# A change to a kernel

A Trainium2 kernel in Tile for eight cores. Each change is traced through the code before it is run; then its result is given, and at the end why.

## The inputs

From the reference program:

~~~python
D_MODEL = 1024
BATCH = 1
SEQ = 256
DEPTH = 2
ROPE_THETA = 10000.0
NORM_EPS = 1e-6
Q_BLOCK = 128
A_HEADS = 8
A_NOPE = 64
A_ROPE = 32
A_KV_RANK = 128
A_V_DIM = 64
A_SCALE = (A_NOPE + A_ROPE) ** -0.5
IDX_HEADS = 8
IDX_DIM = 64
TOPK_MAX = 256
B_HEADS = 4
B_QK_DIM = 64
B_V_DIM = 2 * B_QK_DIM
C_HEADS = 16
C_GROUPS = 4
C_HPG = C_HEADS // C_GROUPS
C_DIM = 64
CMP_LEN = 32
CMP_STRIDE = 16
CMP_HIDDEN = 128
SEL_BLOCK = 64
SEL_TOPN = 16
WINDOW = 512
C_Q_BLOCK = 16
D_FF = -(-8 * D_MODEL // (3 * 256)) * 256
EVEN_SPLITS = [A_HEADS * A_NOPE, A_HEADS * A_ROPE, A_KV_RANK, A_ROPE, IDX_HEADS * IDX_DIM, IDX_DIM, IDX_HEADS,
               B_HEADS * 2 * B_QK_DIM, B_HEADS * 2 * B_QK_DIM, B_HEADS * B_V_DIM]
EVEN_IN = sum(EVEN_SPLITS)
ODD_SPLITS = [C_HEADS * C_DIM] + [C_GROUPS * C_DIM] * 6 + [C_HEADS * 3]
ODD_IN = sum(ODD_SPLITS)
kernel_name = 'hybrid_dsa_diff_nsa_trunk'
_drawn_inputs = setup_float32
def setup_float32(seed: int = 0) -> dict:
    key = jax.random.key(0)
    k = jax.random.split(key, 19)
    n_even = (DEPTH + 1) // 2
    n_odd = DEPTH // 2
    out_gain = (2 * DEPTH) ** -0.5
    return {
        'x': jax.random.normal(k[0], (BATCH, SEQ, D_MODEL), jnp.float32),
        'norm_mix': _gain(k[1], (DEPTH, D_MODEL)),
        'norm_ffn': _gain(k[2], (DEPTH, D_MODEL)),
        'norm_final': _gain(k[3], (D_MODEL,)),
        'ev_w_in': _w(k[4], (n_even, D_MODEL, EVEN_IN), D_MODEL),
        'ev_kv_gain': _gain(k[5], (n_even, A_KV_RANK)),
        'ev_w_uk': _w(k[6], (n_even, A_HEADS, A_NOPE, A_KV_RANK), A_KV_RANK),
        'ev_w_uv': _w(k[7], (n_even, A_HEADS, A_KV_RANK, A_V_DIM), A_KV_RANK),
        'ev_lambda': 0.1 * jax.random.normal(k[8], (n_even, 4, B_QK_DIM), jnp.float32),
        'ev_subln': _gain(k[9], (n_even, B_V_DIM)),
        'ev_w_out': _w(k[10], (n_even, D_MODEL, D_MODEL), D_MODEL, out_gain),
        'od_w_in': _w(k[11], (n_odd, D_MODEL, ODD_IN), D_MODEL),
        'od_cmp_pe': 0.1 * jax.random.normal(k[12], (n_odd, 2, CMP_LEN, C_DIM), jnp.float32),
        'od_cmp_w1': _w(k[13], (n_odd, 2, CMP_LEN * C_DIM, CMP_HIDDEN), CMP_LEN * C_DIM),
        'od_cmp_w2': _w(k[14], (n_odd, 2, CMP_HIDDEN, C_DIM), CMP_HIDDEN),
        'od_w_out': _w(k[15], (n_odd, D_MODEL, D_MODEL), D_MODEL, out_gain),
        'ffn_w_gate': _w(k[16], (DEPTH, D_MODEL, D_FF), D_MODEL),
        'ffn_w_up': _w(k[17], (DEPTH, D_MODEL, D_FF), D_MODEL),
        'ffn_w_down': _w(k[18], (DEPTH, D_FF, D_MODEL), D_FF, out_gain),
    }
def setup_float32(seed=0):
    import zlib
    import numpy as np
    out = dict(_drawn_inputs(seed))
    spreads = {}
    factors = {'norm_mix': 3.728,
     'norm_ffn': 4.942,
     'norm_final': 9.046,
     'ev_kv_gain': 8.0,
     'ev_subln': 8.0,
     'od_cmp_pe': 14.114}
    for name, (base, spread) in spreads.items():
        noise = np.random.default_rng([zlib.crc32(name.encode()), seed]).standard_normal(out[name].shape)
        drawn = base * np.exp(spread * noise) if base else spread * noise
        out[name] = __import__('jax').numpy.asarray(drawn.astype(out[name].dtype))
    for name, factor in factors.items():
        out[name] = (out[name] * factor).astype(out[name].dtype)
    return out
def setup_inputs():
    return {k: jnp.asarray(v).astype(jnp.bfloat16) for k, v in setup_float32(0).items()}
~~~

## The kernel

This version passes the check below. Parts that the changes do not touch are left out, as marked.

~~~python
import math
import ml_dtypes
import numpy as np
from concourse import bass, mybir
from concourse.masks import make_identity
F32 = mybir.dt.float32
BF = mybir.dt.bfloat16
ALU = mybir.AluOpType
ACTF = mybir.ActivationFunctionType
AX = mybir.AxisListType
G8 = [list(range(8))]
NEG = -1.0e30
EPS = 1e-6
FCH = ((0, 128), (128, 128), (256, 96))
def input_shard_spec():
    c8 = ("core_a", "core_b", "hbm")
    return {
        "ffn_w_gate": (None, None, c8),
        "ffn_w_up": (None, None, c8),
        "ffn_w_down": (None, c8, None),
        "ev_w_out": (None, None, c8),
        "od_w_out": (None, None, c8),
    }
def _rope_tab(d):
    inv = (10000.0 ** (-np.arange(0, d, 2, dtype=np.float32) / np.float32(d))).astype(np.float32)
    ang = (np.arange(256, dtype=np.float32)[:, None] * inv[None, :]).astype(np.float32)
    c, s = np.cos(ang), np.sin(ang)
    return np.concatenate([c, c, -s, s], axis=1).astype(np.float32)
def _tables():
    bf = ml_dtypes.bfloat16
    p = np.arange(128)
    r64, r32 = _rope_tab(64), _rope_tab(32)
    rt = np.concatenate([r64, r32], 1).reshape(2, 128, 192).transpose(1, 0, 2).reshape(128, 384)
    esel = (p[:, None] % 32 == np.arange(32)[None, :]).astype(np.float32)
    iwm = np.zeros((128, 2, 8), np.float32)
    for r in range(2):
        iwm[p, r, r * 4 + p // 32] = 1.0
    t = (np.arange(2)[None, :] * 128 + p[:, None])
    valid = (t >= 31).astype(np.float32)
    cend = np.arange(16) * 16 + 31
    cmpb = np.where(cend[None, None, :] <= t[:, :, None], 0.0, NEG).astype(np.float32)
    cmpb[:, :, 15] = NEG
    static = np.concatenate([rt, esel, iwm.reshape(128, 16), valid, cmpb.reshape(128, 32)], 1).astype(np.float32)
    tri = np.where(p[None, :] <= p[:, None], 0.0, NEG)
    r4 = np.zeros((128, 128), np.float32)
    r4[np.arange(128) % 32, np.arange(128)] = 1.0
    r4[32:] = 0
    sbf = np.concatenate([tri, r4, cmpb.reshape(128, 32)], 1).astype(bf)
    full = np.where(np.arange(256)[None, :] <= np.arange(256)[:, None], 0.0, NEG)
    percore = np.zeros((8, 128, 512), np.float32)
    percorebf = np.zeros((8, 128, 512), bf)
    for c in range(8):
        sel = np.zeros((2, 128, 128), np.float32)
        tt, base = c // 4, (c % 4) * 32
        sel[tt, base + np.arange(128) % 32, np.arange(128)] = 1.0
        percore[c, :, :256] = sel.transpose(1, 0, 2).reshape(128, 256)
        percore[c, :32, 256:] = full[c * 32:(c + 1) * 32]
        percorebf[c, :, :256] = full[(c % 2) * 128:(c % 2) * 128 + 128].astype(bf)
        percorebf[c, :32, 256:] = full[c * 32:(c + 1) * 32].astype(bf)
    return static, sbf, percore, percorebf
def kernel(tc, ins, outs):
    nc = tc.nc
    out = outs[0]
    V, S, G, PE, SY = nc.vector, nc.scalar, nc.gpsimd, nc.tensor, nc.sync
    static, sbf, percore, percorebf = _tables()
    d_static = nc.inline_tensor(static, name="t_static")
    d_sbf = nc.inline_tensor(sbf, name="t_sbf")
    d_pc = nc.inline_tensor(percore, name="t_percore")
    d_pcb = nc.inline_tensor(percorebf, name="t_percorebf")
    with tc.sbuf_pool(name="sb", bufs=1) as pool, \
# ... lines 71 to 74 left out
        def sb(shape, dt, name, tag=None, bufs=1):
            if tag is None:
                return pool.tile(shape, dt, name=name)
            return pool.tile(shape, dt, name=name, tag=tag, bufs=bufs)
        def pm(shape, name, dt=F32):
            cnt[0] += 1
            return pmm.tile(shape, dt, name=f"{name}{cnt[0]}", tag="mm")
        def pt(shape, name, dt):
            cnt[0] += 1
            return ptr.tile(shape, dt, name=f"{name}{cnt[0]}", tag="tr")
        def mm(o, l, r, start=True, stop=True):
            PE.matmul(o, l, r, start=start, stop=stop, skip_group_check=True)
        def allgather(dst, src, pattern="R p f -> S p R f"):
            with tc.collective(replica_groups=G8, shared_outs=[dst], sems=1) as cc:
                (recv,) = cc.sems
                inc = cc.remote_dma_broadcast_einops(dst, src, remote_sem=recv, repeat=pattern)
                cc.wait_inc(recv, inc, acquire=[dst])
        def alltoall(dst, src, pattern="R p S f -> S p R f"):
            with tc.collective(replica_groups=G8, shared_outs=[dst], sems=1) as cc:
                (recv,) = cc.sems
                inc = cc.remote_dma_broadcast_einops(dst, src, remote_sem=recv, rearrange=pattern)
                cc.wait_inc(recv, inc, acquire=[dst])
        x_tok = sb([128, 2, 1024], BF, "x_tok")
        xr = ins["x"][0].rearrange("(t p) f -> p t f", p=128)
        SY.dma_start(out=x_tok[:, 0, :], in_=xr[:, 0, :])
        gl = sb([32, 128], BF, "gl")
        SY.dma_start(out=gl[0:16, :], in_=ins["norm_mix"].rearrange("l (k p) -> (l k) p", p=128))
        SY.dma_start(out=gl[16:32, :], in_=ins["norm_ffn"].rearrange("l (k p) -> (l k) p", p=128))
        SY.dma_start(out=x_tok[:, 1, :], in_=xr[:, 1, :])
        pid = SY.partition_id()
        hb = pid // 2
        wev = ins["ev_w_in"][0].rearrange("(k p) n -> p k n", p=128)
        O_IQ, O_IK = 928, 1440
        wI = sb([128, 8, 136], BF, "wI")
        SY.dma_start(out=wI[:, :, 0:64], in_=wev[:, :, bass.ds(pid * 64 + O_IQ, 64)])
        SY.dma_start(out=wI[:, :, 64:136], in_=wev[:, :, O_IK:O_IK + 72])
        tab = sb([128, 466], F32, "tab")
        SY.dma_start(out=tab[:], in_=d_static[:, :])
        wA = sb([128, 8, 256], BF, "wA")
        SY.dma_start(out=wA[:, :, 0:64], in_=wev[:, :, bass.ds(pid * 64, 64)])
        SY.dma_start(out=wA[:, :, 64:96], in_=wev[:, :, bass.ds(pid * 32 + 512, 32)])
        SY.dma_start(out=wA[:, :, 96:256], in_=wev[:, :, 768:928])
        pcf = sb([128, 512], F32, "pcf")
        SY.dma_start(out=pcf[:], in_=d_pc[bass.ds(pid, 1), :, :].rearrange("a p f -> p (a f)"))
        sbt = sb([128, 288], BF, "sbt")
        SY.dma_start(out=sbt[:], in_=d_sbf[:, :])
        pcb = sb([128, 512], BF, "pcb")
        SY.dma_start(out=pcb[:], in_=d_pcb[bass.ds(pid, 1), :, :].rearrange("a p f -> p (a f)"))
        wukb = sb([64, 8, 128], BF, "wukb")
        SY.dma_start(out=wukb[:], in_=ins["ev_w_uk"][0].rearrange("h d c -> d h c"))
        kvg = sb([128, 128], BF, "kvg")
        SY.dma_start(out=kvg[:], in_=ins["ev_kv_gain"][0:1, :].to_broadcast([128, 128]))
        wB = sb([128, 8, 384], BF, "wB")
        for i, o in enumerate((1512, 2024, 2536)):
            SY.dma_start(out=wB[:, :, i * 128:(i + 1) * 128], in_=wev[:, :, bass.ds(hb * 128 + o, 128)])
        wuv = sb([128, 8, 64], BF, "wuv")
        SY.dma_start(out=wuv[:], in_=ins["ev_w_uv"][0].rearrange("h c d -> c h d"))
        slg = sb([128, 128], BF, "slg")
        SY.dma_start(out=slg[:], in_=ins["ev_subln"][0:1, :].to_broadcast([128, 128]))
        lamb = sb([128, 256], BF, "lamb")
        SY.dma_start(out=lamb[:], in_=ins["ev_lambda"].rearrange("a i d -> a (i d)").to_broadcast([128, 256]))
        xoc = sb([128, 2, 128], BF, "xoc")
        SY.dma_start(out=xoc[:], in_=xr[:, :, bass.ds(pid * 128, 128)])
        wo0 = sb([128, 8, 128], BF, "wo0")
        SY.dma_start(out=wo0[:], in_=ins["ev_w_out"][0].rearrange("(k p) n -> p k n", p=128))
        def load_ffn(l):
            wg = sb([128, 8, 352], BF, f"wg{l}")
            SY.dma_start(out=wg[:], in_=ins["ffn_w_gate"][l].rearrange("(k p) n -> p k n", p=128))
            wu = sb([128, 8, 352], BF, f"wu{l}")
            SY.dma_start(out=wu[:], in_=ins["ffn_w_up"][l].rearrange("(k p) n -> p k n", p=128))
            wd = sb([128, 3, 1024], BF, f"wd{l}")
            SY.dma_start(out=wd[:, 0:2, :], in_=ins["ffn_w_down"][l, 0:256, :].rearrange("(k p) n -> p k n", p=128))
            SY.dma_start(out=wd[0:96, 2, :], in_=ins["ffn_w_down"][l, 256:352, :])
            return wg, wu, wd
# ... lines 149 to 151 left out
        SY.dma_start(out=w1[:, :, 0:128], in_=wod[:, :, bass.ds(pid * 128, 128)])
        for dst, o in ((128, 1536), (192, 2048), (256, 1024), (320, 1792), (384, 2304), (448, 1280)):
            SY.dma_start(out=w1[:, :, dst:dst + 64], in_=wod[:, :, bass.ds(hb * 64 + o, 64)])
        SY.dma_start(out=w1[:, :, 512:518], in_=wod[:, :, bass.ds(pid * 6 + 2560, 6)])
        cw1 = sb([128, 2, 16, 128], BF, "cw1")
        SY.dma_start(out=cw1[:, 0], in_=ins["od_cmp_w1"][0, 0].rearrange("(l p) e -> p l e", p=128))
        SY.dma_start(out=cw1[:, 1], in_=ins["od_cmp_w1"][0, 1].rearrange("(l p) e -> p l e", p=128))
        cw2 = sb([128, 2, 64], BF, "cw2")
        SY.dma_start(out=cw2[:], in_=ins["od_cmp_w2"][0].rearrange("i e d -> e i d"))
        pel = sb([32, 128], BF, "pel")
        SY.dma_start(out=pel[:], in_=ins["od_cmp_pe"][0].rearrange("i (l m) d -> (i l) (m d)", m=2))
        wo1 = sb([128, 8, 128], BF, "wo1")
        SY.dma_start(out=wo1[:], in_=ins["od_w_out"][0].rearrange("(k p) n -> p k n", p=128))
        ffw1 = load_ffn(1)
        gfin = sb([128, 1024], BF, "gfin")
        SY.dma_start(out=gfin[:], in_=ins["norm_final"][:].unsqueeze(0).to_broadcast([128, 1024]))
        idb = sb([128, 128], BF, "idb")
        make_identity(nc, idb[:])
        idf = sb([128, 128], F32, "idf")
        make_identity(nc, idf[:])
        mhalf = sb([128, 2], F32, "mhalf")
        G.memset(mhalf[:], -0.5)
        onesb = sb([128, 1], BF, "onesb")
        G.memset(onesb[:], 1.0)
        ropet = tab[:, 0:384].rearrange("p (t c) -> p t c", t=2)
        cos64, sin64 = ropet[:, :, 0:64], ropet[:, :, 64:128]
        cos32, sin32 = ropet[:, :, 128:160], ropet[:, :, 160:192]
        esel = tab[:, 384:416]
        iwm = tab[:, 416:432].rearrange("p (r h) -> p r h", r=2)
        valid = tab[:, 432:434]
        trib = sbt[:, 0:128]
        r4b = sbt[0:32, 128:256]
        cmpb = sbt[:, 256:288].rearrange("p (t n) -> p t n", t=2)
        selc = pcf[:, 0:256].rearrange("p (t n) -> p t n", t=2)
        cown = pcf[0:32, 256:512]
        cbh = pcb[:, 0:256]
        cownb = pcb[0:32, 256:512]
        def rsqrt_col(dst, ss, n, w=2):
            tmp = pool.tile([128, w], F32, name=f"rs{cnt[0]}")
            cnt[0] += 1
            V.tensor_scalar(tmp[:], ss, 1.0 / n, EPS, ALU.mult, ALU.add)
            G.tensor_tensor(dst, tmp[:], mhalf[:, 0:w], ALU.pow)
        pgT = pt([128, 32], "pgT", BF)
        PE.transpose(pgT[:], gl[:], idb[0:32, 0:32])
        gT = sb([128, 32], F32, "gT")
        V.tensor_copy(gT[:], pgT[:])
        xhi = sb([128, 8, 256], BF, "xhi")
        xlo = sb([128, 8, 256], BF, "xlo")
        for k in range(8):
            px = pt([128, 256], "px", BF)
            for t in range(2):
                PE.transpose(px[:, t * 128:(t + 1) * 128], x_tok[:, t, k * 128:(k + 1) * 128], idb[:])
            S.activation(xhi[:, k, :], px[:], ACTF.Copy, scale=gT[:, k:k + 1])
            V.scalar_tensor_tensor(xlo[:, k, :], px[:], gT[:, k:k + 1], xhi[:, k, :], ALU.mult, ALU.subtract)
        ssx = sb([128, 2], F32, "ssx")
        junk = sb([128, 1024], BF, "junk")
        for t in range(2):
            S.activation(junk[:], x_tok[:, t, :], ACTF.Square, accum_out=ssx[:, t:t + 1])
        rx = sb([128, 2], F32, "rx")
        rsqrt_col(rx[:], ssx[:], 1024.0)
        def proj_hilo(w, n, name):
            ps = [pm([128, n], name) for _ in range(2)]
            for k in range(8):
                for t in range(2):
                    mm(ps[t][:], xhi[:, k, t * 128:(t + 1) * 128], w[:, k, :], start=(k == 0), stop=False)
                    mm(ps[t][:], xlo[:, k, t * 128:(t + 1) * 128], w[:, k, :], start=False, stop=(k == 7))
            return ps
        def rope(dst, src, c, s, h, t1, eng):
            eng.tensor_tensor(t1, src, c, ALU.mult)
            eng.tensor_tensor(dst[:, :, 0:h], src[:, :, h:2 * h], s[:, :, 0:h], ALU.mult)
            eng.tensor_tensor(dst[:, :, h:2 * h], src[:, :, 0:h], s[:, :, h:2 * h], ALU.mult)
            eng.tensor_tensor(dst, dst, t1, ALU.add)
        pI = proj_hilo(wI, 136, "pI")
        yI = sb([128, 2, 136], F32, "yI")
        yIr = sb([128, 2, 128], F32, "yIr")
        tI = sb([128, 2, 128], F32, "tI")
        for t in range(2):
            S.activation(yI[:, t, :], pI[t][:], ACTF.Copy, scale=rx[:, t:t + 1])
            rope(yIr[:, t].rearrange("p (w d) -> p w d", w=2), yI[:, t, 0:128].rearrange("p (w d) -> p w d", w=2),
                 cos64[:, t:t + 1, :].to_broadcast([128, 2, 64]), sin64[:, t:t + 1, :].to_broadcast([128, 2, 64]), 32,
                 tI[:, t].rearrange("p (w d) -> p w d", w=2), V)
        piq = pt([64, 256], "piq", F32)
        for t in range(2):
            PE.transpose(piq[:, t * 128:(t + 1) * 128], yIr[:, t, 0:64], idf[:])
        sendI = sb([64, 256], F32, "sendI")
        V.tensor_copy(sendI[:], piq[:])
        recvI = sb([64, 8, 32], F32, "recvI")
        alltoall(recvI[:], sendI[:].rearrange("p (s f) -> p s f", s=8))
        pik = pt([64, 256], "pik", F32)
        for t in range(2):
            PE.transpose(pik[:, t * 128:(t + 1) * 128], yIr[:, t, 64:128], idf[:])
        ikT = sb([64, 256], F32, "ikT")
        S.copy(ikT[:], pik[:])
        piw = pm([128, 8], "piw")
        for t in range(2):
            mm(piw[:], selc[:, t, :], yI[:, t, 128:136], start=(t == 0), stop=(t == 1))
        iwt = sb([128, 2, 8], F32, "iwt")
        V.tensor_tensor(iwt[:], piw[:].unsqueeze(1).to_broadcast([128, 2, 8]), iwm, ALU.mult)
        iwc = sb([128, 2], F32, "iwc")
        V.reduce_sum(iwc[:], iwt[:], axis=AX.X)
        pA = proj_hilo(wA, 256, "pA")
        yA = sb([128, 2, 256], F32, "yA")
        for t in range(2):
            S.activation(yA[:, t, :], pA[t][:], ACTF.Copy, scale=rx[:, t:t + 1])
        recvIf = recvI[:].rearrange("p r f -> p (r f)")
        psc = pm([32, 256], "psc")
        for r in range(2):
            pr = pm([128, 256], "prel")
            mm(pr[:], recvIf[:, r * 128:(r + 1) * 128], ikT[:])
            rel = sb([128, 256], F32, f"rel{r}")
            V.tensor_scalar(rel[:], pr[:], 0.0, iwc[:, r:r + 1], ALU.max, ALU.mult)
            mm(psc[:], esel, rel[:], start=(r == 0), stop=(r == 1))
        wk = [sb([32, 256], F32, f"wk{i}") for i in range(2)]
        V.tensor_tensor(wk[0][:], psc[:], cown, ALU.add)
        m8 = sb([32, 8, 8], F32, "m8")
        with tc.high_priority():
            for i in range(8):
                V.max(m8[:, i, :], wk[i % 2][:])
                V.match_replace(wk[(i + 1) % 2][:], m8[:, i, :], wk[i % 2][:], -3.0e38)
            biasA = sb([32, 256], BF, "biasA")
            V.tensor_scalar(biasA[:], wk[0][:], -2.0e38, NEG, ALU.is_gt, ALU.mult)
        wuk = sb([64, 8, 128], F32, "wuk")
        G.tensor_copy(wuk[:], wukb[:])
        kvgf = sb([128, 128], F32, "kvgf")
        G.tensor_copy(kvgf[:], kvg[:])
        ssc = sb([128, 2], F32, "ssc")
        for t in range(2):
            S.activation(junk[:, 0:128], yA[:, t, 96:224], ACTF.Square, accum_out=ssc[:, t:t + 1])
        rc = sb([128, 2], F32, "rc")
        rsqrt_col(rc[:], ssc[:], 128.0)
        ckv = sb([128, 2, 128], F32, "ckv")
        ckvb = sb([128, 2, 128], BF, "ckvb")
        for t in range(2):
            V.scalar_tensor_tensor(ckv[:, t, :], yA[:, t, 96:224], rc[:, t:t + 1], kvgf[:], ALU.mult, ALU.mult)
        G.tensor_copy(ckvb[:], ckv[:])
        qr = sb([128, 2, 32], F32, "qr")
        kr = sb([128, 2, 32], F32, "kr")
        t32 = sb([128, 2, 2, 32], F32, "t32")
        rope(qr[:], yA[:, :, 64:96], cos32, sin32, 16, t32[:, 0], G)
        rope(kr[:], yA[:, :, 224:256], cos32, sin32, 16, t32[:, 1], G)
        pq = pt([64, 512], "pq", F32)
        for t in range(2):
            PE.transpose(pq[:, t * 128:(t + 1) * 128], yA[:, t, 0:64], idf[:])
            PE.transpose(pq[0:32, 256 + t * 128:256 + (t + 1) * 128], qr[:, t, :], idf[:])
        sendQ = sb([64, 2, 256], F32, "sendQ")
        G.memset(sendQ[32:64, 1, :], 0.0)
        S.copy(sendQ[:, 0, :], pq[:, 0:256])
        S.copy(sendQ[0:32, 1, :], pq[0:32, 256:512])
        recvQ = sb([64, 2, 8, 32], F32, "recvQ")
        for a in range(2):
            alltoall(recvQ[:, a], sendQ[:, a, :].rearrange("p (s f) -> p s f", s=8))
        pk = pt([128, 256], "pk", F32)
        for t in range(2):
            PE.transpose(pk[:, t * 128:(t + 1) * 128], ckv[:, t, :], idf[:])
# ... lines 306 to 309 left out
            PE.transpose(pkr[:, t * 128:(t + 1) * 128], kr[:, t, :], idf[:])
        krT = sb([32, 256], F32, "krT")
        S.copy(krT[:], pkr[:])
        pql = pm([128, 256], "pql")
        for h in range(8):
            mm(pql[:, h * 32:(h + 1) * 32], wuk[:, h, :], recvQ[:, 0, h, :])
        qlT = sb([128, 256], F32, "qlT")
        S.copy(qlT[:], pql[:])
        rqf = recvQ[0:32, 1].rearrange("p r f -> p (r f)")
        sA = []
        for r in range(2):
            ps = pacc.tile([128, 256], F32, name=f"sA{r}", tag="acc")
            mm(ps[:], qlT[:, r * 128:(r + 1) * 128], ckvT[:], start=True, stop=False)
            mm(ps[:], rqf[:, r * 128:(r + 1) * 128], krT[:], start=False, stop=False)
            mm(ps[:], r4b, cownb, start=False, stop=False)
            sA.append(ps)
        pB = proj_hilo(wB, 384, "pB")
        yB = sb([128, 2, 256], F32, "yB")
        vB = sb([128, 2, 128], BF, "vB")
        yBr = sb([128, 2, 256], F32, "yBr")
        tB = sb([128, 2, 256], F32, "tB")
        for t in range(2):
            S.activation(yB[:, t, :], pB[t][:, 0:256], ACTF.Copy, scale=rx[:, t:t + 1])
            S.activation(vB[:, t, :], pB[t][:, 256:384], ACTF.Copy, scale=rx[:, t:t + 1])
            rope(yBr[:, t].rearrange("p (w d) -> p w d", w=4), yB[:, t].rearrange("p (w d) -> p w d", w=4),
                 cos64[:, t:t + 1, :].to_broadcast([128, 4, 64]), sin64[:, t:t + 1, :].to_broadcast([128, 4, 64]), 32,
                 tB[:, t].rearrange("p (w d) -> p w d", w=4), G)
        pqb = pt([128, 256], "pqb", F32)
        for t in range(2):
            PE.transpose(pqb[:, t * 128:(t + 1) * 128], yBr[:, t, 0:128], idf[:])
        spid = S.partition_id()
        qbT = sb([128, 128], F32, "qbT")
        S.copy(qbT[:], pqb[:, bass.ds((spid % 2) * 128, 128)])
        pkb = pt([128, 256], "pkb", F32)
        for t in range(2):
            PE.transpose(pkb[:, t * 128:(t + 1) * 128], yBr[:, t, 128:256], idf[:])
        kbT = sb([128, 256], F32, "kbT")
        S.copy(kbT[:], pkb[:])
        pb, denB, mxB, nmB = [], sb([128, 2], F32, "denB"), sb([128, 2], F32, "mxB"), sb([128, 2], F32, "nmB")
# ... lines 349 to 399 left out
        def fold(w, gcol, eng):
            for k in range(8):
                eng.tensor_scalar(w[:, k, :], w[:, k, :], gT[:, gcol + k:gcol + k + 1], 1.0, ALU.mult, ALU.mult)
        SC = 96.0 ** -0.5
# ... lines 404 to 427 left out
        V.tensor_copy(oaT[:], poa[:])
        oaAll = sb([128, 8, 4, 32], BF, "oaAll")
        allgather(oaAll[:].rearrange("p r a f -> p r (a f)"), oaT[:].rearrange("p a f -> p (a f)"))
        pxo = pm([128, 256], "pxo", BF)
        for t in range(2):
            PE.transpose(pxo[:, t * 128:(t + 1) * 128], xoc[:, t, :], idb[:])
        xo = sb([128, 256], F32, "xo")
        S.copy(xo[:], pxo[:])
        fold(ffw0[0], 16, G)
        fold(ffw0[1], 16, G)
        pmix = pm([128, 256], "pmix")
# ... lines 439 to 443 left out
        V.tensor_tensor(x1[:], pmix[:], xo[:], ALU.add)
        def share(xf, name):
            xb = sb([128, 256], BF, f"{name}b")
            V.tensor_copy(xb[:], xf[:])
            xa = sb([128, 8, 256], BF, f"{name}all", "xall", 2)
            allgather(xa[:], xb[:])
            return xa
# ... lines 451 to 463 left out
        def ffn(l, xres, xa, w):
            wg, wu, wd = w
            actT = sb([128, 3, 256], BF, f"actT{l}")
            r = None
            for t in range(2):
                pg, pu = pm([128, 352], "pg"), pm([128, 352], "pu")
                for k in range(8):
                    mm(pg[:], xa[:, k, t * 128:(t + 1) * 128], wg[:, k, :], start=(k == 0), stop=(k == 7))
                for k in range(8):
                    mm(pu[:], xa[:, k, t * 128:(t + 1) * 128], wu[:, k, :], start=(k == 0), stop=(k == 7))
                if r is None:
                    r = stats(xa, f"f{l}")
                sg = sb([128, 352], F32, f"sg{l}{t}", "sg", 2)
                S.activation(sg[:], pg[:], ACTF.Silu, scale=r[:, t:t + 1])
                a = sb([128, 352], BF, f"a{l}{t}", "aa", 2)
                V.scalar_tensor_tensor(a[:], pu[:], r[:, t:t + 1], sg[:], ALU.mult, ALU.mult)
                pT = pt([128, 3, 128], "pactT", BF)
                for i, (o, n) in enumerate(FCH):
                    PE.transpose(pT[0:n, i, :], a[:, o:o + n], idb[:])
                V.tensor_copy(actT[:, 0:2, t * 128:(t + 1) * 128], pT[:, 0:2, :])
                S.copy(actT[0:96, 2, t * 128:(t + 1) * 128], pT[0:96, 2, :])
            pd = sb([128, 8, 256], BF, f"pd{l}", "pd")
            for n in range(8):
                ps = pm([128, 256], "pdn")
                for i, (o, sz) in enumerate(FCH):
                    mm(ps[:], wd[0:sz, i, n * 128:(n + 1) * 128], actT[0:sz, i, :], start=(i == 0), stop=(i == 2))
                (S.copy if n % 2 else V.tensor_copy)(pd[:, n, :], ps[:])
            rd = sb([128, 8, 256], BF, f"rd{l}", "rd")
            alltoall(rd[:], pd[:])
            ps = pm([128, 256], "prd")
            for c in range(8):
                mm(ps[:], idb[:], rd[:, c, :], start=(c == 0), stop=(c == 7))
            xn = sb([128, 256], F32, f"xn{l}")
            V.tensor_tensor(xn[:], ps[:], xres[:], ALU.add)
            return xn
        x1a = share(x1, "x1")
        x2 = ffn(0, x1, x1a, ffw0)
        x2a = share(x2, "x2")
        fold(w1, 8, G)
        p1, pgt = [], pt([128, 2, 6], "pgate", F32)
# ... lines 504 to 514 left out
        t1 = sb([128, 2, 320], BF, "t1")
# ... lines 516 to 581 left out
        po = pacc.tile([128, 256], F32, name="po", tag="acc")
# ... lines 583 to 659 left out
            of = sb([128, 1024], BF, f"of{t}", "of", 2)
# ... lines 661 to 663 left out
~~~

## The check

Each version is built for the chip and then run in the instruction-level simulator with its race detector on. The run must end, and the outputs must be finite and agree with the reference within bounds. A version can fail by a data race, a semaphore race, a deadlock, NaN or inf, wrong values, a read of memory that it has not written, or a refusal by the build. The simulator fills memory that was never written with NaN and refuses most reads of bytes that still belong to an earlier tile. Tile gives a tile its slot at its first write; tiles of one tag take their slots in the order in which the code first writes them, while other ready work may be reordered; a deadlock over slots is found when the kernel is built.

## Change 1, to the kernel above

~~~diff
--- before.py
+++ after.py
@@ -34,27 +34,24 @@
     esel = (p[:, None] % 32 == np.arange(32)[None, :]).astype(np.float32)
     iwm = np.zeros((128, 2, 8), np.float32)
     for r in range(2):
-        iwm[p, r, r * 4 + p // 32] = 1.0
+        iwm[p, r, 2 * (p // 32) + r] = 1.0
     t = (np.arange(2)[None, :] * 128 + p[:, None])
     valid = (t >= 31).astype(np.float32)
     cend = np.arange(16) * 16 + 31
     cmpb = np.where(cend[None, None, :] <= t[:, :, None], 0.0, NEG).astype(np.float32)
     cmpb[:, :, 15] = NEG
-    static = np.concatenate([rt, esel, iwm.reshape(128, 16), valid, cmpb.reshape(128, 32)], 1).astype(np.float32)
+    esel4 = (p[:, None] % 32 == p[None, :] % 32).astype(np.float32)
+    static = np.concatenate([rt, esel, iwm.reshape(128, 16), valid, esel4], 1).astype(np.float32)
     tri = np.where(p[None, :] <= p[:, None], 0.0, NEG)
     r4 = np.zeros((128, 128), np.float32)
     r4[np.arange(128) % 32, np.arange(128)] = 1.0
     r4[32:] = 0
     sbf = np.concatenate([tri, r4, cmpb.reshape(128, 32)], 1).astype(bf)
     full = np.where(np.arange(256)[None, :] <= np.arange(256)[:, None], 0.0, NEG)
-    percore = np.zeros((8, 128, 512), np.float32)
+    percore = np.zeros((8, 128, 192), np.float32)
     percorebf = np.zeros((8, 128, 512), bf)
     for c in range(8):
-        sel = np.zeros((2, 128, 128), np.float32)
-        tt, base = c // 4, (c % 4) * 32
-        sel[tt, base + np.arange(128) % 32, np.arange(128)] = 1.0
-        percore[c, :, :256] = sel.transpose(1, 0, 2).reshape(128, 256)
-        percore[c, :32, 256:] = full[c * 32:(c + 1) * 32]
+        percore[c] = np.concatenate([r64, r32], 1)[c * 32 + p % 32]
         percorebf[c, :, :256] = full[(c % 2) * 128:(c % 2) * 128 + 128].astype(bf)
         percorebf[c, :32, 256:] = full[c * 32:(c + 1) * 32].astype(bf)
     return static, sbf, percore, percorebf
@@ -94,6 +91,10 @@
                 (recv,) = cc.sems
                 inc = cc.remote_dma_broadcast_einops(dst, src, remote_sem=recv, rearrange=pattern)
                 cc.wait_inc(recv, inc, acquire=[dst])
+        spid = S.partition_id()
+        x_own = sb([128, 1024], BF, "x_own")
+        S.dma_start(out=x_own[:].rearrange("(a p) f -> a p f", a=4),
+                    in_=ins["x"][0, bass.ds(spid * 32, 32), :].unsqueeze(0).to_broadcast([4, 32, 1024]))
         x_tok = sb([128, 2, 1024], BF, "x_tok")
         xr = ins["x"][0].rearrange("(t p) f -> p t f", p=128)
         SY.dma_start(out=x_tok[:, 0, :], in_=xr[:, 0, :])
@@ -101,29 +102,29 @@
         SY.dma_start(out=gl[0:16, :], in_=ins["norm_mix"].rearrange("l (k p) -> (l k) p", p=128))
         SY.dma_start(out=gl[16:32, :], in_=ins["norm_ffn"].rearrange("l (k p) -> (l k) p", p=128))
         SY.dma_start(out=x_tok[:, 1, :], in_=xr[:, 1, :])
+        wev = ins["ev_w_in"][0].rearrange("(k p) n -> p k n", p=128)
+        wX = sb([128, 8, 584], BF, "wX")
+        for i in range(2):
+            SY.dma_start(out=wX[:, 4 * i:4 * i + 4, :], in_=wev[:, 4 * i:4 * i + 4, 928:1512])
+        tab = sb([128, 562], F32, "tab")
+        SY.dma_start(out=tab[:], in_=d_static[:, :])
         pid = SY.partition_id()
         hb = pid // 2
-        wev = ins["ev_w_in"][0].rearrange("(k p) n -> p k n", p=128)
-        O_IQ, O_IK = 928, 1440
-        wI = sb([128, 8, 136], BF, "wI")
-        SY.dma_start(out=wI[:, :, 0:64], in_=wev[:, :, bass.ds(pid * 64 + O_IQ, 64)])
-        SY.dma_start(out=wI[:, :, 64:136], in_=wev[:, :, O_IK:O_IK + 72])
-        tab = sb([128, 466], F32, "tab")
-        SY.dma_start(out=tab[:], in_=d_static[:, :])
-        wA = sb([128, 8, 256], BF, "wA")
-        SY.dma_start(out=wA[:, :, 0:64], in_=wev[:, :, bass.ds(pid * 64, 64)])
-        SY.dma_start(out=wA[:, :, 64:96], in_=wev[:, :, bass.ds(pid * 32 + 512, 32)])
-        SY.dma_start(out=wA[:, :, 96:256], in_=wev[:, :, 768:928])
-        pcf = sb([128, 512], F32, "pcf")
+        pcf = sb([128, 192], F32, "pcf")
         SY.dma_start(out=pcf[:], in_=d_pc[bass.ds(pid, 1), :, :].rearrange("a p f -> p (a f)"))
+        pcb = sb([128, 512], BF, "pcb")
+        SY.dma_start(out=pcb[:], in_=d_pcb[bass.ds(pid, 1), :, :].rearrange("a p f -> p (a f)"))
+        wQ = sb([128, 8, 928], BF, "wQ", "W1")
+        SY.dma_start(out=wQ[:, :, 768:928], in_=wev[:, :, 768:928])
+        for i in range(2):
+            SY.dma_start(out=wQ[:, 4 * i:4 * i + 4, 0:768], in_=wev[:, 4 * i:4 * i + 4, 0:768])
+        wukb = sb([128, 4, 128], BF, "wukb")
+        for r in range(2):
+            SY.dma_start(out=wukb[r * 64:r * 64 + 64], in_=ins["ev_w_uk"][0].rearrange("(j r) d c -> r d j c", r=2)[r])
+        kvg = sb([128, 128], BF, "kvg")
+        SY.dma_start(out=kvg[:], in_=ins["ev_kv_gain"][0:1, :].to_broadcast([128, 128]))
         sbt = sb([128, 288], BF, "sbt")
         SY.dma_start(out=sbt[:], in_=d_sbf[:, :])
-        pcb = sb([128, 512], BF, "pcb")
-        SY.dma_start(out=pcb[:], in_=d_pcb[bass.ds(pid, 1), :, :].rearrange("a p f -> p (a f)"))
-        wukb = sb([64, 8, 128], BF, "wukb")
-        SY.dma_start(out=wukb[:], in_=ins["ev_w_uk"][0].rearrange("h d c -> d h c"))
-        kvg = sb([128, 128], BF, "kvg")
-        SY.dma_start(out=kvg[:], in_=ins["ev_kv_gain"][0:1, :].to_broadcast([128, 128]))
         wB = sb([128, 8, 384], BF, "wB")
         for i, o in enumerate((1512, 2024, 2536)):
             SY.dma_start(out=wB[:, :, i * 128:(i + 1) * 128], in_=wev[:, :, bass.ds(hb * 128 + o, 128)])
@@ -138,10 +139,10 @@
         wo0 = sb([128, 8, 128], BF, "wo0")
         SY.dma_start(out=wo0[:], in_=ins["ev_w_out"][0].rearrange("(k p) n -> p k n", p=128))
         def load_ffn(l):
-            wg = sb([128, 8, 352], BF, f"wg{l}")
-            SY.dma_start(out=wg[:], in_=ins["ffn_w_gate"][l].rearrange("(k p) n -> p k n", p=128))
-            wu = sb([128, 8, 352], BF, f"wu{l}")
-            SY.dma_start(out=wu[:], in_=ins["ffn_w_up"][l].rearrange("(k p) n -> p k n", p=128))
+            wgu = sb([128, 8, 704], BF, f"wgu{l}", "W1" if l else None)
+            wg, wu = wgu[:, :, 0:352], wgu[:, :, 352:704]
+            SY.dma_start(out=wg, in_=ins["ffn_w_gate"][l].rearrange("(k p) n -> p k n", p=128))
+            SY.dma_start(out=wu, in_=ins["ffn_w_up"][l].rearrange("(k p) n -> p k n", p=128))
             wd = sb([128, 3, 1024], BF, f"wd{l}")
             SY.dma_start(out=wd[:, 0:2, :], in_=ins["ffn_w_down"][l, 0:256, :].rearrange("(k p) n -> p k n", p=128))
             SY.dma_start(out=wd[0:96, 2, :], in_=ins["ffn_w_down"][l, 256:352, :])
@@ -153,23 +154,11 @@
         for dst, o in ((128, 1536), (192, 2048), (256, 1024), (320, 1792), (384, 2304), (448, 1280)):
             SY.dma_start(out=w1[:, :, dst:dst + 64], in_=wod[:, :, bass.ds(hb * 64 + o, 64)])
         SY.dma_start(out=w1[:, :, 512:518], in_=wod[:, :, bass.ds(pid * 6 + 2560, 6)])
-        cw1 = sb([128, 2, 16, 128], BF, "cw1")
-        SY.dma_start(out=cw1[:, 0], in_=ins["od_cmp_w1"][0, 0].rearrange("(l p) e -> p l e", p=128))
-        SY.dma_start(out=cw1[:, 1], in_=ins["od_cmp_w1"][0, 1].rearrange("(l p) e -> p l e", p=128))
-        cw2 = sb([128, 2, 64], BF, "cw2")
-        SY.dma_start(out=cw2[:], in_=ins["od_cmp_w2"][0].rearrange("i e d -> e i d"))
-        pel = sb([32, 128], BF, "pel")
-        SY.dma_start(out=pel[:], in_=ins["od_cmp_pe"][0].rearrange("i (l m) d -> (i l) (m d)", m=2))
-        wo1 = sb([128, 8, 128], BF, "wo1")
-        SY.dma_start(out=wo1[:], in_=ins["od_w_out"][0].rearrange("(k p) n -> p k n", p=128))
-        ffw1 = load_ffn(1)
-        gfin = sb([128, 1024], BF, "gfin")
-        SY.dma_start(out=gfin[:], in_=ins["norm_final"][:].unsqueeze(0).to_broadcast([128, 1024]))
         idb = sb([128, 128], BF, "idb")
         make_identity(nc, idb[:])
         idf = sb([128, 128], F32, "idf")
         make_identity(nc, idf[:])
-        mhalf = sb([128, 2], F32, "mhalf")
+        mhalf = sb([128, 4], F32, "mhalf")
         G.memset(mhalf[:], -0.5)
         onesb = sb([128, 1], BF, "onesb")
         G.memset(onesb[:], 1.0)
@@ -182,8 +171,8 @@
         trib = sbt[:, 0:128]
         r4b = sbt[0:32, 128:256]
         cmpb = sbt[:, 256:288].rearrange("p (t n) -> p t n", t=2)
-        selc = pcf[:, 0:256].rearrange("p (t n) -> p t n", t=2)
-        cown = pcf[0:32, 256:512]
+        esel4 = tab[:, 434:562]
+        co64, so64, co32, so32 = pcf[:, 0:64], pcf[:, 64:128], pcf[:, 128:160], pcf[:, 160:192]
         cbh = pcb[:, 0:256]
         cownb = pcb[0:32, 256:512]
         def rsqrt_col(dst, ss, n, w=2):
@@ -195,6 +184,16 @@
         PE.transpose(pgT[:], gl[:], idb[0:32, 0:32])
         gT = sb([128, 32], F32, "gT")
         V.tensor_copy(gT[:], pgT[:])
+        junk = sb([128, 1024], BF, "junk")
+        pxo = pt([128, 8, 32], "pxo", BF)
+        for k in range(8):
+            PE.transpose(pxo[:, k, :], x_own[0:32, k * 128:(k + 1) * 128], idb[0:32, 0:32])
+        xof = sb([128, 8, 32], F32, "xof")
+        xoh = sb([128, 8, 2, 32], BF, "xoh")
+        V.tensor_tensor(xof[:], pxo[:], gT[:, 0:8].unsqueeze(2).to_broadcast([128, 8, 32]), ALU.mult)
+        S.copy(xoh[:, :, 0, :], xof[:])
+        V.tensor_tensor(xoh[:, :, 1, :], xof[:], xoh[:, :, 0, :], ALU.subtract)
+        xohf = xoh[:].rearrange("p k a q -> p k (a q)")
         xhi = sb([128, 8, 256], BF, "xhi")
         xlo = sb([128, 8, 256], BF, "xlo")
         for k in range(8):
@@ -203,12 +202,12 @@
                 PE.transpose(px[:, t * 128:(t + 1) * 128], x_tok[:, t, k * 128:(k + 1) * 128], idb[:])
             S.activation(xhi[:, k, :], px[:], ACTF.Copy, scale=gT[:, k:k + 1])
             V.scalar_tensor_tensor(xlo[:, k, :], px[:], gT[:, k:k + 1], xhi[:, k, :], ALU.mult, ALU.subtract)
-        ssx = sb([128, 2], F32, "ssx")
-        junk = sb([128, 1024], BF, "junk")
+        ssx = sb([128, 3], F32, "ssx")
         for t in range(2):
             S.activation(junk[:], x_tok[:, t, :], ACTF.Square, accum_out=ssx[:, t:t + 1])
-        rx = sb([128, 2], F32, "rx")
-        rsqrt_col(rx[:], ssx[:], 1024.0)
+        S.activation(junk[:], x_own[:], ACTF.Square, accum_out=ssx[:, 2:3])
+        rx = sb([128, 3], F32, "rx")
+        rsqrt_col(rx[:], ssx[:], 1024.0, w=3)
         def proj_hilo(w, n, name):
             ps = [pm([128, n], name) for _ in range(2)]
             for k in range(8):
@@ -216,53 +215,75 @@
                     mm(ps[t][:], xhi[:, k, t * 128:(t + 1) * 128], w[:, k, :], start=(k == 0), stop=False)
                     mm(ps[t][:], xlo[:, k, t * 128:(t + 1) * 128], w[:, k, :], start=False, stop=(k == 7))
             return ps
+        def rope_parts(u, v, src, c, s, h, eng):
+            eng.tensor_tensor(u, src, c, ALU.mult)
+            eng.tensor_tensor(v[:, :, 0:h], src[:, :, h:2 * h], s[:, :, 0:h], ALU.mult)
+            eng.tensor_tensor(v[:, :, h:2 * h], src[:, :, 0:h], s[:, :, h:2 * h], ALU.mult)
         def rope(dst, src, c, s, h, t1, eng):
-            eng.tensor_tensor(t1, src, c, ALU.mult)
-            eng.tensor_tensor(dst[:, :, 0:h], src[:, :, h:2 * h], s[:, :, 0:h], ALU.mult)
-            eng.tensor_tensor(dst[:, :, h:2 * h], src[:, :, 0:h], s[:, :, h:2 * h], ALU.mult)
+            rope_parts(t1, dst, src, c, s, h, eng)
             eng.tensor_tensor(dst, dst, t1, ALU.add)
-        pI = proj_hilo(wI, 136, "pI")
-        yI = sb([128, 2, 136], F32, "yI")
-        yIr = sb([128, 2, 128], F32, "yIr")
-        tI = sb([128, 2, 128], F32, "tI")
-        for t in range(2):
-            S.activation(yI[:, t, :], pI[t][:], ACTF.Copy, scale=rx[:, t:t + 1])
-            rope(yIr[:, t].rearrange("p (w d) -> p w d", w=2), yI[:, t, 0:128].rearrange("p (w d) -> p w d", w=2),
-                 cos64[:, t:t + 1, :].to_broadcast([128, 2, 64]), sin64[:, t:t + 1, :].to_broadcast([128, 2, 64]), 32,
-                 tI[:, t].rearrange("p (w d) -> p w d", w=2), V)
-        piq = pt([64, 256], "piq", F32)
-        for t in range(2):
-            PE.transpose(piq[:, t * 128:(t + 1) * 128], yIr[:, t, 0:64], idf[:])
-        sendI = sb([64, 256], F32, "sendI")
-        V.tensor_copy(sendI[:], piq[:])
-        recvI = sb([64, 8, 32], F32, "recvI")
-        alltoall(recvI[:], sendI[:].rearrange("p (s f) -> p s f", s=8))
+        pIQ = pm([128, 336], "pIQ")
+        for g in range(2):
+            n = 328 if g else 256
+            for k in range(8):
+                mm(pIQ[g * 64:g * 64 + 64, 0:n], xohf[:, k, :], wX[:, k, g * 256:g * 256 + n], start=(k == 0), stop=(k == 7))
+        pIK = proj_hilo(wX[:, :, 512:576], 64, "pIK")
+        uq = sb([128, 256], F32, "uq")
+        vq = sb([128, 256], F32, "vq")
+        v4 = lambda a, n=4: a.rearrange("p (w d) -> p w d", w=n)
+        rope_parts(v4(uq[:]), v4(vq[:]), v4(pIQ[:, 0:256]), co64.unsqueeze(1).to_broadcast([128, 4, 64]),
+                   so64.unsqueeze(1).to_broadcast([128, 4, 64]), 32, V)
+        yiw = sb([128, 8], F32, "yiw")
+        S.copy(yiw[64:128, :], pIQ[64:128, 320:328])
+        yk = sb([128, 2, 64], F32, "yk")
+        uk = sb([128, 2, 64], F32, "uk")
+        vk = sb([128, 2, 64], F32, "vk")
+        for t in range(2):
+            S.activation(yk[:, t, :], pIK[t][:], ACTF.Copy, scale=rx[:, t:t + 1])
+        rope_parts(uk[:], vk[:], yk[:], cos64, sin64, 32, V)
         pik = pt([64, 256], "pik", F32)
         for t in range(2):
-            PE.transpose(pik[:, t * 128:(t + 1) * 128], yIr[:, t, 64:128], idf[:])
-        ikT = sb([64, 256], F32, "ikT")
-        S.copy(ikT[:], pik[:])
+            mm(pik[:, t * 128:(t + 1) * 128], uk[:, t, :], idf[:], start=True, stop=False)
+            mm(pik[:, t * 128:(t + 1) * 128], vk[:, t, :], idf[:], start=False, stop=True)
+        def own_t(dst, parts, c0):
+            for j in range(4):
+                g = slice((j // 2) * 64, (j // 2) * 64 + 64)
+                c = c0 + (j % 2) * 128
+                for i, u in enumerate(parts):
+                    mm(dst[:, j, :], u[g, c:c + 128], esel[g, :], start=(i == 0), stop=(i == len(parts) - 1))
+        piq = pt([128, 4, 32], "piq", F32)
+        own_t(piq, (uq, vq), 0)
+        iqT = sb([128, 4, 32], F32, "iqT")
+        V.tensor_copy(iqT[:], piq[:])
+        ikT = sb([128, 256], F32, "ikT")
+        V.tensor_copy(ikT[0:64, :], pik[:])
+        S.copy(ikT[64:128, :], pik[:])
         piw = pm([128, 8], "piw")
-        for t in range(2):
-            mm(piw[:], selc[:, t, :], yI[:, t, 128:136], start=(t == 0), stop=(t == 1))
+        mm(piw[:], esel4[64:128, :], yiw[64:128, :])
         iwt = sb([128, 2, 8], F32, "iwt")
         V.tensor_tensor(iwt[:], piw[:].unsqueeze(1).to_broadcast([128, 2, 8]), iwm, ALU.mult)
         iwc = sb([128, 2], F32, "iwc")
         V.reduce_sum(iwc[:], iwt[:], axis=AX.X)
-        pA = proj_hilo(wA, 256, "pA")
-        yA = sb([128, 2, 256], F32, "yA")
-        for t in range(2):
-            S.activation(yA[:, t, :], pA[t][:], ACTF.Copy, scale=rx[:, t:t + 1])
-        recvIf = recvI[:].rearrange("p r f -> p (r f)")
         psc = pm([32, 256], "psc")
         for r in range(2):
             pr = pm([128, 256], "prel")
-            mm(pr[:], recvIf[:, r * 128:(r + 1) * 128], ikT[:])
+            mm(pr[:], iqT[r * 64:r * 64 + 64].rearrange("p j q -> p (j q)"), ikT[r * 64:r * 64 + 64, :])
             rel = sb([128, 256], F32, f"rel{r}")
             V.tensor_scalar(rel[:], pr[:], 0.0, iwc[:, r:r + 1], ALU.max, ALU.mult)
             mm(psc[:], esel, rel[:], start=(r == 0), stop=(r == 1))
+        pK = proj_hilo(wQ[:, :, 768:928], 160, "pK")
+        yA = sb([128, 2, 160], F32, "yA")
+        for t in range(2):
+            S.activation(yA[:, t, :], pK[t][:], ACTF.Copy, scale=rx[:, t:t + 1])
+        pQ = pm([128, 384], "pQ")
+        for g in range(2):
+            for c, n, o in ((0, 256, g * 256), (256, 128, 512 + g * 128)):
+                for k in range(8):
+                    mm(pQ[g * 64:g * 64 + 64, c:c + n], xohf[:, k, :], wQ[:, k, o:o + n], start=(k == 0), stop=(k == 7))
+        yQ = sb([128, 384], F32, "yQ")
+        S.activation(yQ[:], pQ[:], ACTF.Copy, scale=rx[:, 2:3])
         wk = [sb([32, 256], F32, f"wk{i}") for i in range(2)]
-        V.tensor_tensor(wk[0][:], psc[:], cown, ALU.add)
+        V.tensor_tensor(wk[0][:], psc[:], cownb, ALU.add)
         m8 = sb([32, 8, 8], F32, "m8")
         with tc.high_priority():
             for i in range(8):
@@ -270,36 +291,30 @@
                 V.match_replace(wk[(i + 1) % 2][:], m8[:, i, :], wk[i % 2][:], -3.0e38)
             biasA = sb([32, 256], BF, "biasA")
             V.tensor_scalar(biasA[:], wk[0][:], -2.0e38, NEG, ALU.is_gt, ALU.mult)
-        wuk = sb([64, 8, 128], F32, "wuk")
+        wuk = sb([128, 4, 128], F32, "wuk")
         G.tensor_copy(wuk[:], wukb[:])
         kvgf = sb([128, 128], F32, "kvgf")
         G.tensor_copy(kvgf[:], kvg[:])
         ssc = sb([128, 2], F32, "ssc")
         for t in range(2):
-            S.activation(junk[:, 0:128], yA[:, t, 96:224], ACTF.Square, accum_out=ssc[:, t:t + 1])
+            S.activation(junk[:, 0:128], yA[:, t, 0:128], ACTF.Square, accum_out=ssc[:, t:t + 1])
         rc = sb([128, 2], F32, "rc")
-        rsqrt_col(rc[:], ssc[:], 128.0)
+        tmpc = sb([128, 2], F32, "tmpc")
+        G.tensor_scalar(tmpc[:], ssc[:], 1.0 / 128.0, EPS, ALU.mult, ALU.add)
+        G.tensor_tensor(rc[:], tmpc[:], mhalf[:, 0:2], ALU.pow)
         ckv = sb([128, 2, 128], F32, "ckv")
         ckvb = sb([128, 2, 128], BF, "ckvb")
         for t in range(2):
-            V.scalar_tensor_tensor(ckv[:, t, :], yA[:, t, 96:224], rc[:, t:t + 1], kvgf[:], ALU.mult, ALU.mult)
+            S.activation(ckv[:, t, :], yA[:, t, 0:128], ACTF.Copy, scale=rc[:, t:t + 1])
+        G.tensor_tensor(ckv[:], ckv[:], kvgf[:].unsqueeze(1).to_broadcast([128, 2, 128]), ALU.mult)
         G.tensor_copy(ckvb[:], ckv[:])
-        qr = sb([128, 2, 32], F32, "qr")
+        uQ = sb([128, 128], F32, "uQ")
+        vQ = sb([128, 128], F32, "vQ")
+        rope_parts(v4(uQ[:]), v4(vQ[:]), v4(yQ[:, 256:384]), co32.unsqueeze(1).to_broadcast([128, 4, 32]),
+                   so32.unsqueeze(1).to_broadcast([128, 4, 32]), 16, G)
         kr = sb([128, 2, 32], F32, "kr")
-        t32 = sb([128, 2, 2, 32], F32, "t32")
-        rope(qr[:], yA[:, :, 64:96], cos32, sin32, 16, t32[:, 0], G)
-        rope(kr[:], yA[:, :, 224:256], cos32, sin32, 16, t32[:, 1], G)
-        pq = pt([64, 512], "pq", F32)
-        for t in range(2):
-            PE.transpose(pq[:, t * 128:(t + 1) * 128], yA[:, t, 0:64], idf[:])
-            PE.transpose(pq[0:32, 256 + t * 128:256 + (t + 1) * 128], qr[:, t, :], idf[:])
-        sendQ = sb([64, 2, 256], F32, "sendQ")
-        G.memset(sendQ[32:64, 1, :], 0.0)
-        S.copy(sendQ[:, 0, :], pq[:, 0:256])
-        S.copy(sendQ[0:32, 1, :], pq[0:32, 256:512])
-        recvQ = sb([64, 2, 8, 32], F32, "recvQ")
-        for a in range(2):
-            alltoall(recvQ[:, a], sendQ[:, a, :].rearrange("p (s f) -> p s f", s=8))
+        t32 = sb([128, 2, 32], F32, "t32")
+        rope(kr[:], yA[:, :, 128:160], cos32, sin32, 16, t32[:], G)
         pk = pt([128, 256], "pk", F32)
         for t in range(2):
             PE.transpose(pk[:, t * 128:(t + 1) * 128], ckv[:, t, :], idf[:])
@@ -310,39 +325,50 @@
             PE.transpose(pkr[:, t * 128:(t + 1) * 128], kr[:, t, :], idf[:])
         krT = sb([32, 256], F32, "krT")
         S.copy(krT[:], pkr[:])
+        pqn = pt([128, 4, 32], "pqn", F32)
+        own_t(pqn, (yQ,), 0)
+        qTn = sb([128, 4, 32], F32, "qTn")
+        S.copy(qTn[:], pqn[:])
+        pqr = pt([32, 8, 32], "pqr", F32)
+        for h in range(8):
+            g = slice((h // 4) * 64, (h // 4) * 64 + 64)
+            for i, u in enumerate((uQ, vQ)):
+                mm(pqr[:, h, :], u[g, (h % 4) * 32:(h % 4) * 32 + 32], esel[g, :], start=(i == 0), stop=(i == 1))
+        qrT = sb([32, 256], F32, "qrT")
+        S.copy(qrT[:], pqr[:].rearrange("p h q -> p (h q)"))
         pql = pm([128, 256], "pql")
         for h in range(8):
-            mm(pql[:, h * 32:(h + 1) * 32], wuk[:, h, :], recvQ[:, 0, h, :])
+            r = slice((h % 2) * 64, (h % 2) * 64 + 64)
+            mm(pql[:, h * 32:(h + 1) * 32], wuk[r, h // 2, :], qTn[r, h // 2, :])
         qlT = sb([128, 256], F32, "qlT")
         S.copy(qlT[:], pql[:])
-        rqf = recvQ[0:32, 1].rearrange("p r f -> p (r f)")
         sA = []
         for r in range(2):
             ps = pacc.tile([128, 256], F32, name=f"sA{r}", tag="acc")
             mm(ps[:], qlT[:, r * 128:(r + 1) * 128], ckvT[:], start=True, stop=False)
-            mm(ps[:], rqf[:, r * 128:(r + 1) * 128], krT[:], start=False, stop=False)
+            mm(ps[:], qrT[:, r * 128:(r + 1) * 128], krT[:], start=False, stop=False)
             mm(ps[:], r4b, cownb, start=False, stop=False)
             sA.append(ps)
         pB = proj_hilo(wB, 384, "pB")
         yB = sb([128, 2, 256], F32, "yB")
         vB = sb([128, 2, 128], BF, "vB")
-        yBr = sb([128, 2, 256], F32, "yBr")
-        tB = sb([128, 2, 256], F32, "tB")
+        uB = sb([128, 2, 256], F32, "uB")
+        vBr = sb([128, 2, 256], F32, "vBr")
         for t in range(2):
             S.activation(yB[:, t, :], pB[t][:, 0:256], ACTF.Copy, scale=rx[:, t:t + 1])
             S.activation(vB[:, t, :], pB[t][:, 256:384], ACTF.Copy, scale=rx[:, t:t + 1])
-            rope(yBr[:, t].rearrange("p (w d) -> p w d", w=4), yB[:, t].rearrange("p (w d) -> p w d", w=4),
-                 cos64[:, t:t + 1, :].to_broadcast([128, 4, 64]), sin64[:, t:t + 1, :].to_broadcast([128, 4, 64]), 32,
-                 tB[:, t].rearrange("p (w d) -> p w d", w=4), G)
+            rope_parts(v4(uB[:, t]), v4(vBr[:, t]), v4(yB[:, t]), cos64[:, t:t + 1, :].to_broadcast([128, 4, 64]),
+                       sin64[:, t:t + 1, :].to_broadcast([128, 4, 64]), 32, G)
         pqb = pt([128, 256], "pqb", F32)
         for t in range(2):
-            PE.transpose(pqb[:, t * 128:(t + 1) * 128], yBr[:, t, 0:128], idf[:])
-        spid = S.partition_id()
+            mm(pqb[:, t * 128:(t + 1) * 128], uB[:, t, 0:128], idf[:], start=True, stop=False)
+            mm(pqb[:, t * 128:(t + 1) * 128], vBr[:, t, 0:128], idf[:], start=False, stop=True)
         qbT = sb([128, 128], F32, "qbT")
         S.copy(qbT[:], pqb[:, bass.ds((spid % 2) * 128, 128)])
         pkb = pt([128, 256], "pkb", F32)
         for t in range(2):
-            PE.transpose(pkb[:, t * 128:(t + 1) * 128], yBr[:, t, 128:256], idf[:])
+            mm(pkb[:, t * 128:(t + 1) * 128], uB[:, t, 128:256], idf[:], start=True, stop=False)
+            mm(pkb[:, t * 128:(t + 1) * 128], vBr[:, t, 128:256], idf[:], start=False, stop=True)
         kbT = sb([128, 256], F32, "kbT")
         S.copy(kbT[:], pkb[:])
         pb, denB, mxB, nmB = [], sb([128, 2], F32, "denB"), sb([128, 2], F32, "mxB"), sb([128, 2], F32, "nmB")
@@ -428,11 +454,11 @@
         V.tensor_copy(oaT[:], poa[:])
         oaAll = sb([128, 8, 4, 32], BF, "oaAll")
         allgather(oaAll[:].rearrange("p r a f -> p r (a f)"), oaT[:].rearrange("p a f -> p (a f)"))
-        pxo = pm([128, 256], "pxo", BF)
-        for t in range(2):
-            PE.transpose(pxo[:, t * 128:(t + 1) * 128], xoc[:, t, :], idb[:])
+        pxr = pm([128, 256], "pxr", BF)
+        for t in range(2):
+            PE.transpose(pxr[:, t * 128:(t + 1) * 128], xoc[:, t, :], idb[:])
         xo = sb([128, 256], F32, "xo")
-        S.copy(xo[:], pxo[:])
+        S.copy(xo[:], pxr[:])
         fold(ffw0[0], 16, G)
         fold(ffw0[1], 16, G)
         pmix = pm([128, 256], "pmix")
@@ -497,6 +523,19 @@
             V.tensor_tensor(xn[:], ps[:], xres[:], ALU.add)
             return xn
         x1a = share(x1, "x1")
+        cw1 = sb([128, 2, 16, 128], BF, "cw1")
+        G.tensor_copy(cw1[0:1, 0, 0, 0:1], x1a[0:1, 0, 0:1])
+        SY.dma_start(out=cw1[:, 0], in_=ins["od_cmp_w1"][0, 0].rearrange("(l p) e -> p l e", p=128))
+        SY.dma_start(out=cw1[:, 1], in_=ins["od_cmp_w1"][0, 1].rearrange("(l p) e -> p l e", p=128))
+        cw2 = sb([128, 2, 64], BF, "cw2")
+        SY.dma_start(out=cw2[:], in_=ins["od_cmp_w2"][0].rearrange("i e d -> e i d"))
+        pel = sb([32, 128], BF, "pel")
+        SY.dma_start(out=pel[:], in_=ins["od_cmp_pe"][0].rearrange("i (l m) d -> (i l) (m d)", m=2))
+        wo1 = sb([128, 8, 128], BF, "wo1")
+        SY.dma_start(out=wo1[:], in_=ins["od_w_out"][0].rearrange("(k p) n -> p k n", p=128))
+        ffw1 = load_ffn(1)
+        gfin = sb([128, 1024], BF, "gfin")
+        SY.dma_start(out=gfin[:], in_=ins["norm_final"][:].unsqueeze(0).to_broadcast([128, 1024]))
         x2 = ffn(0, x1, x1a, ffw0)
         x2a = share(x2, "x2")
         fold(w1, 8, G)
~~~

### Trace

1. The diff in order.
 - Tables: `iwm` remapped to head `2*(p//32)+r`; `static` loses f32 `cmpb` (32 columns) and gains `esel4` (128), so `tab` is 432+2+128 = 562; `percore` becomes `[8,128,192]`, holding rope rows.
 - Loads: `x_own` on the ACT queue; `wX` 584 columns; `wQ` 928 columns under tag `W1`; `wukb` `[128,4,128]`; `wB` unchanged.
 - `load_ffn`: one `wgu` tile, tag `W1` for l=1. `cw1`, `cw2`, `pel`, `wo1`, `ffw1`, `gfin` move behind `x1a`.
 - `mhalf` 4 wide, `junk` earlier, new `pxo`, `xof`, `xoh`; `ssx`/`rx` 3 wide.
 - Indexer: `pIQ`, `pIK`, `rope_parts`, `own_t`, `piq`, `iqT`, a doubled `ikT`; both alltoalls removed from the A path.
 - `pK`, `pQ`, `yQ`; `wk[0]` adds `cownb`; `rc` and `ckv` recoded.
 - `pqn`, `pqr`, `qrT`, `pql` with K=64 halves; B rope sums in PSUM; `pxo` renamed `pxr`; loads re-placed.

2. Tables and indices. `pcf` slices 0:64, 64:128, 128:160, 160:192 match `concatenate([r64, r32], 1)` with widths 128+64. Row `c*32 + p%32` is the own token for every partition. `rsqrt_col(..., w=3)` reads `mhalf[:, 0:3]`, inside width 4. Shapes agree.

3. Does the `x_own` load reach the intended partitions? `x_own[:].rearrange("(a p) f -> a p f", a=4)` gives dim 0 step 32 rows and dim 1 step one row. The Trainium skill's DMA rules warn that an SBUF-side pattern whose non-leading dim steps whole partitions mis-addresses on the chip, since the partition comes from dim 0 alone, yet it builds and runs. A destination walked through a shape register is exempt. Whether this DMA is lowered or split otherwise, and whether the simulator applies the chip's addressing, is not visible. If it does, partitions 1 to 31 stay unwritten and `PE.transpose(pxo[:, k, :], x_own[0:32, ...])` reads NaN. This stays open as a possible fault.

4. `xoh`: `pxo` is 8*32*2 = 512 B per partition. `xof = pxo*gT` on Vector has one PSUM input, which is legal. `xohf[:, k, :]` has 64 columns: hi q=0..31, then lo. So a 64-row matmul output holds hi at rows 0–31 and lo at 32–63, and `esel` (`p % 32 == col`) adds them.

5. `pIQ`: g=0 writes partitions 0–63, columns 0:256, from `wX` 0:256 (heads 0–3). g=1 writes 64–127, columns 0:328, from 256:584: heads 4–7, the 64 key columns, then 8 weights at 320:328. `yiw[64:128]` reads exactly those. Row width is 336*4 = 1344 B, one bank. The two groups lie in different quadrants, so `start` on one leaves the other's written-bits alone. Both use K=128, so these are column tiles, which the skill lets share a bank. This closes.

6. `pIQ` is not scaled by `rx`. Scores for one query row are multiplied by a positive constant in q and again in the weights; selection by rank per row is unchanged. `biasA` takes only the selected set. Adding `cownb` in bf16 keeps masked entries near -1e30, above the -2e38 threshold. No wrong value here.

7. Head mapping. `own_t` j=0,1 read rows 0–63 at columns 0 and 128; j=2,3 rows 64–127. Chunk j holds heads 2j, 2j+1, with head 2j+r at output partitions r*64. `pr` for r has rows j*32+q, head 2j+r; `iwm` gives the same. `wukb[r*64...]` from `"(j r) d c -> r d j c"` matches `wuk[r, h // 2, :]`. For `pqr`, head h is column block h%4 of group h//4, as in `o = 512 + g*128`. All agree.

8. Do the K=64 matmuls in `own_t` collide in PSUM? `mm(dst[:, j, :], u[g, c:c + 128], esel[g, :], ...)` has operands on partitions 0–63 for j=0,1 and 64–127 for j=2,3. All four write `piq[:, j, :]`: 128 partitions, offsets 0, 128, 256, 384 B, one bank. At j=1, i=1 the row tile is 0; the very next matmul, j=2, i=0, is row tile 64 in the same bank and quadrants. The Trainium skill's PSUM page says different row tiles cannot access the same bank at the same time, that software must order them, and that two such writes into one bank × quadrant raise the collision error. Its tensor-engine page says disjoint row groups run concurrently, starts about 4 ns apart. Tile gives two TensorE instructions only queue order, which does not cover row tiles. No instruction of another engine stands between j=1 and j=2, so nothing separates them. The finding follows: a PSUM bank conflict.

9. The pattern recurs. `own_t(pqn, (yQ,), 0)` crosses at j=2 in the same way. `pqr` crosses from h=3 (rows 0–63) to h=4 (rows 64–127) in one bank. `pql` alternates on every head: `r = slice((h % 2) * 64, ...)`, h=0 rows 0–63, h=1 rows 64–127, h=7 rows 64–127, all in one 1 KiB output. The old `wuk` was `[64,8,128]`, so its rows were always 0–63 and no crossing existed. By contrast `pr` takes a new tile per r, so it stays separate.

10. `sA` mixes K=128 with K=32 at row 0. Those tiles overlap in rows, so they are not disjoint and the concurrency of step 8 does not arise.

11. `ikT`: Vector and ScalarE both read `pik`; Tile serializes two engines on one bank. `S.copy(ikT[64:128, :], pik[:])` fills the upper half before `pr` with r=1 reads it. `piw` uses rows 64–127 only, in its own tile.

12. Slots: `psc` is held while `pK` and `pQ` come. Its release, the `wk[0]` addition, needs only `psc` and `cownb`, and no later PE result. The number of `mm` slots is left out, but no cycle appears. `W1`: `wQ` (14848 B) is read last by `pQ`; `wgu1` (11264 B) is written after `x1a`. Its wait is on earlier work.

13. `G.tensor_copy(cw1[0:1, 0, 0, 0:1], x1a[0:1, 0, 0:1])` only delays the load that overwrites it. `wg`, `wu` are now views; `w[:, k, :]` still works in `fold` and `ffn`. Early uses of the moved tiles would be in left-out lines and are not judged.

14. The B sums `uB`, `vBr` against `idf` are K=128 accumulations in order; `start` for t=1 comes after t=0 has closed. `G.tensor_scalar` for `tmpc` reads SBUF only. No fault.

15. Ranking: `x_own` comes first in time, but its failure depends on how the DMA is lowered. The row-tile conflict in `piq`, repeated in `pqn`, `pqr` and `pql`, follows from printed lines with no ordering between the writes. The forecast is a bank conflict reported as a race; a pass remains if the checker does not model row-tile concurrency.

Verdict before the run: it fails with a data race (chance of passing: 35 in 100).

### Result

The version read memory that it had not written, or went out of bounds.

~~~text
concourse.bass_interp.WorkerFailure: Worker process crashed during simulation: 1 (exit code 1), 2 (exit code 1), 3 (exit code 1), 4 (exit code 1), 5 (exit code 1), 6 (exit code 1), 7 (exit code 1), 8 (exit code 1)
Worker 1 raised ValueError: x_own_108: access pattern [[32768, 4], [1, 32768]] at element offset 0, with 2-byte elements, spans bytes [0, 65536) of each partition, counted from the tensor's first byte there, but the tensor's bytes there are [0, 2048). On trn2 a run past the end does not wrap into the next partition: it lands on whatever is allocated after the tensor in the same one. Keep the access inside the tensor, or allocate one tensor that covers the whole range
(The other workers' errors are in this exception's `raised`, and on stderr.)
~~~

## Why change 1 failed

Another version passed the same check. Against the failing version (the hunks that bear on the fault; 2 others are left out):

~~~diff
--- before.py
+++ after.py
@@ -93,8 +93,8 @@
                 cc.wait_inc(recv, inc, acquire=[dst])
         spid = S.partition_id()
         x_own = sb([128, 1024], BF, "x_own")
-        S.dma_start(out=x_own[:].rearrange("(a p) f -> a p f", a=4),
-                    in_=ins["x"][0, bass.ds(spid * 32, 32), :].unsqueeze(0).to_broadcast([4, 32, 1024]))
+        for a in range(4):
+            S.dma_start(out=x_own[a * 32:a * 32 + 32, :], in_=ins["x"][0, bass.ds(spid * 32, 32), :])
         x_tok = sb([128, 2, 1024], BF, "x_tok")
         xr = ins["x"][0].rearrange("(t p) f -> p t f", p=128)
         SY.dma_start(out=x_tok[:, 0, :], in_=xr[:, 0, :])
~~~

The `x_own` load is at fault: `S.dma_start(out=x_own[:].rearrange("(a p) f -> a p f", a=4), ...)`. One row of `x_own` is 1024 elements, 2048 bytes. The rearranged destination has dim 0 stepping 32 rows (32*1024 = 32768 elements, count 4). Rows p and columns f then merge into one run of 32*1024 = 32768 elements, giving the printed `[[32768, 4], [1, 32768]]`. Partitions come from dim 0 alone, so the run stays in one partition: 32768*2 = 65536 bytes against 2048 owned. The simulator refuses it as out of bounds; all eight workers crashed, and the message printed is worker 1's.

The repair's four loads into `x_own[a * 32:a * 32 + 32, :]` put the partitions in dim 0 with step one row. This cures the addressing. The two hunks left out do not bear on this message.

The deciding rule is in the DMA page of the Trainium skill: non-leading steps over whole partitions mis-address, and a run past the tensor's end lands in the next bytes of the same partition. The message repeats the second half. A chip would be harmed too: rows the code meant for other partitions overwrite other SBUF data, and most of `x_own` stays unwritten.

The trace in hindsight. Step 3 found the right line and rule but left it open: whether the simulator "applies the chip's addressing, is not visible". The product 32*1024*2 against 2048 bytes was never formed, and the shape-register exemption was raised with nothing in the printed call to suggest it. The destination's pattern is static; only the source has `bass.ds(spid * 32, 32)`. Step 3 also pictured only unwritten rows, missing the overrun.

Step 15 then ranked the PSUM conflict above a load that comes first in the code, though the fault of step 3 is certain on every schedule. So the verdict had the failure right and its kind wrong: no race was reported.

Steps 8 and 9 name a real hazard by the skill: different row tiles in one bank and quadrant. The run stopped earlier, so it was not run. What the passing version does in `own_t`, `pqr` and `pql` is not printed here. Step 9's "`pr` takes a new tile per r" holds.

To carry over. When a DMA views an SBUF tile with the partition axis split, as in `"(a p) f -> a p f"`, compare the bytes of the later dims with the tensor's row: the partition comes from dim 0 alone, so a longer run leaves the tensor.
